# Start of the first input projection: prompt chunk feeds 1 and 2 moved inside the first `pair` of matmul blocks

A Trainium2 kernel in Tile, reviewed for correctness before it was run.

## The reference

~~~python
import jax, jax.numpy as jnp
from jax import lax
import numpy as np
D_MODEL = 1024
BATCH = 1
SEQ = 1024
DEPTH = 2
DEC_BATCH = 8
DEC_SEQ = 8
PAST_LEN = 1024
PAGE_SIZE = 128
CONV_DIM = D_MODEL // 2
CONV_WIDTH = 31
SB_HEADS = 8
SB_HEAD_DIM = 64
SB_DIM = SB_HEADS * SB_HEAD_DIM
SB_BIAS_INIT = -6.0
Q_BLOCK = 128
SC_DIM = D_MODEL // 2
SC_WIDTH = 3
POOL_DIM = D_MODEL // 2
POOL_WINDOWS = (2, 4, 8, 16)
POOL_GROUP = POOL_DIM // len(POOL_WINDOWS)
POOL_MAX = max(POOL_WINDOWS)
FFN_DIM = ((-(-8 * D_MODEL // 3) + 255) // 256) * 256
N_EVEN = (DEPTH + 1) // 2
N_ODD = DEPTH // 2
EPS = 1e-6
kernel_name = "hybrid_conformer_stickbreak_shortconv_pool_decode_step"
def rms_norm(x, g):
    xf = x.astype(jnp.float32)
    y = xf * lax.rsqrt(jnp.mean(xf * xf, axis=-1, keepdims=True) + EPS)
    return (y * g.astype(jnp.float32)).astype(x.dtype)
def layer_norm(x, g, b):
    xf = x.astype(jnp.float32)
    mu = jnp.mean(xf, axis=-1, keepdims=True)
    var = jnp.mean(jnp.square(xf - mu), axis=-1, keepdims=True)
    y = (xf - mu) * lax.rsqrt(var + EPS) * g.astype(jnp.float32) + b.astype(jnp.float32)
    return y.astype(x.dtype)
def causal_depthwise_conv(ext, w):
    c = ext.shape[-1]
    return lax.conv_general_dilated(ext, w[:, None, :].astype(ext.dtype), window_strides=(1,), padding='VALID',
                                    dimension_numbers=('NWC', 'WIO', 'NWC'), feature_group_count=c)
def stick_breaking_attention(q, k, v, bias, q_pos, k_pos):
    n, lq, h, dh = q.shape
    qb = min(Q_BLOCK, lq)
    nb = lq // qb
    scale = dh ** -0.5
    qs = q.reshape(n, nb, qb, h, dh).transpose(1, 0, 2, 3, 4)
    ps = q_pos.reshape(nb, qb)
    bias_f = bias.astype(jnp.float32)[None, :, None, None]
    def block(args):
        qblk, pblk = args
        z = jnp.einsum('nqhd,nkhd->nhqk', qblk, k, preferred_element_type=jnp.float32) * scale + bias_f
        mask = k_pos[None, :] < pblk[:, None]
        log_1m = jnp.where(mask, jax.nn.log_sigmoid(-z), 0.0)
        after = lax.cumsum(log_1m, axis=3, reverse=True) - log_1m
        logw = jnp.where(mask, jax.nn.log_sigmoid(z) + after, -jnp.inf)
        wgt = jnp.exp(logw)
        return jnp.einsum('nhqk,nkhd->nqhd', wgt.astype(v.dtype), v)
    out = lax.map(block, (qs, ps))
    return out.transpose(1, 0, 2, 3, 4).reshape(n, lq, h * dh)
def conformer_sb_mixer(hn, conv_prev, k_past, v_past, start, w_in, conv_w, conv_b, ln_g, ln_b, sb_bias, w_out):
    n, L, _ = hn.shape
    proj = hn @ w_in
    a_val, a_gate, q, k, v = jnp.split(
        proj, [CONV_DIM, 2 * CONV_DIM, 2 * CONV_DIM + SB_DIM, 2 * CONV_DIM + 2 * SB_DIM], axis=-1)
    glu = a_val * jax.nn.sigmoid(a_gate)
    ext = jnp.concatenate([conv_prev, glu], axis=1)
    a = causal_depthwise_conv(ext, conv_w) + conv_b
    a = jax.nn.silu(layer_norm(a, ln_g, ln_b))
    new_conv = ext[:, -(CONV_WIDTH - 1):]
    q = q.reshape(n, L, SB_HEADS, SB_HEAD_DIM)
    k = k.reshape(n, L, SB_HEADS, SB_HEAD_DIM)
    v = v.reshape(n, L, SB_HEADS, SB_HEAD_DIM)
    k_all = jnp.concatenate([k_past, k], axis=1)
    v_all = jnp.concatenate([v_past, v], axis=1)
    q_pos = start + jnp.arange(L, dtype=jnp.int32)
    k_pos = jnp.arange(k_all.shape[1], dtype=jnp.int32)
    b = stick_breaking_attention(q, k_all, v_all, sb_bias, q_pos, k_pos)
    out = jnp.concatenate([a, b], axis=-1) @ w_out
    return out, new_conv, k, v
def shortconv_pool_mixer(hn, sc_prev, pool_prev, start, w_in, sc_w, pool_w, pool_scale, w_out):
    n, L, _ = hn.shape
    proj = hn @ w_in
    gb, gc, xv, u = jnp.split(proj, [SC_DIM, 2 * SC_DIM, 3 * SC_DIM], axis=-1)
    ext = jnp.concatenate([sc_prev, gc * xv], axis=1)
    c = gb * causal_depthwise_conv(ext, sc_w)
    new_sc = ext[:, -(SC_WIDTH - 1):]
    p = POOL_MAX - 1
    pext = jnp.concatenate([pool_prev, u], axis=1)
    cs = jnp.pad(jnp.cumsum(pext.astype(jnp.float32), axis=1), ((0, 0), (1, 0), (0, 0)))
    pos = start + jnp.arange(L, dtype=jnp.int32)
    groups = []
    for gi, w in enumerate(POOL_WINDOWS):
        lo, hi = gi * POOL_GROUP, (gi + 1) * POOL_GROUP
        wsum = cs[:, p + 1:p + 1 + L, lo:hi] - cs[:, p + 1 - w:p + 1 - w + L, lo:hi]
        cnt = jnp.minimum(w, pos + 1).astype(jnp.float32)[None, :, None]
        groups.append(wsum / cnt)
    pooled = jnp.concatenate(groups, axis=-1).astype(u.dtype) - u
    pooled = pooled.reshape(n, L, len(POOL_WINDOWS), POOL_GROUP)
    d = jnp.einsum('nlgc,gcd->nlgd', pooled, pool_w).reshape(n, L, POOL_DIM) * pool_scale
    new_pool = pext[:, -p:]
    out = jnp.concatenate([c, d], axis=-1) @ w_out
    return out, new_sc, new_pool
def swiglu(h, w_in, w_out):
    g, u = jnp.split(h @ w_in, 2, axis=-1)
    return (jax.nn.silu(g) * u) @ w_out
def setup_inputs(seed: int = 0) -> dict:
    key = jax.random.key(seed)
    ks = jax.random.split(key, 32)
    n_pages = PAST_LEN // PAGE_SIZE
    n_pool = (5 * DEC_BATCH * n_pages + 3) // 4
    f32 = jnp.float32
    nrm = lambda k, shape, s: (jax.random.normal(k, shape, f32) * s).astype(f32)
    perm = jax.random.permutation(ks[7], n_pool)
    page_table = perm[:DEC_BATCH * n_pages].reshape(DEC_BATCH, n_pages).astype(jnp.int32)
    e_in = 2 * CONV_DIM + 3 * SB_DIM
    o_in = 3 * SC_DIM + POOL_DIM
    return {
        "x_prompt": nrm(ks[0], (BATCH, SEQ, D_MODEL), 1.0),
        "x_sample": nrm(ks[1], (DEC_BATCH, DEC_SEQ, D_MODEL), 1.0),
        "cache_k": nrm(ks[2], (N_EVEN, n_pool, PAGE_SIZE, SB_HEADS, SB_HEAD_DIM), 1.0),
        "cache_v": nrm(ks[3], (N_EVEN, n_pool, PAGE_SIZE, SB_HEADS, SB_HEAD_DIM), 1.0),
        "state_conformer": nrm(ks[4], (N_EVEN, DEC_BATCH, CONV_WIDTH - 1, CONV_DIM), 0.5),
        "state_shortconv": nrm(ks[5], (N_ODD, DEC_BATCH, SC_WIDTH - 1, SC_DIM), 1.0),
        "state_pool": nrm(ks[6], (N_ODD, DEC_BATCH, POOL_MAX - 1, POOL_DIM), 1.0),
        "page_table": page_table,
        "norm_mix_g": 1.0 + nrm(ks[8], (DEPTH, D_MODEL), 0.02),
        "norm_ffn_g": 1.0 + nrm(ks[9], (DEPTH, D_MODEL), 0.02),
        "norm_final_g": 1.0 + nrm(ks[10], (D_MODEL,), 0.02),
        "w_in_even": nrm(ks[11], (N_EVEN, D_MODEL, e_in), D_MODEL ** -0.5),
        "conv_a_w": nrm(ks[12], (N_EVEN, CONV_WIDTH, CONV_DIM), CONV_WIDTH ** -0.5),
        "conv_a_b": nrm(ks[13], (N_EVEN, CONV_DIM), 0.01),
        "ln_a_g": 1.0 + nrm(ks[14], (N_EVEN, CONV_DIM), 0.02),
        "ln_a_b": nrm(ks[15], (N_EVEN, CONV_DIM), 0.01),
        "sb_bias": SB_BIAS_INIT + nrm(ks[24], (N_EVEN, SB_HEADS), 0.5),
        "w_out_even": nrm(ks[16], (N_EVEN, CONV_DIM + SB_DIM, D_MODEL), (CONV_DIM + SB_DIM) ** -0.5),
        "w_in_odd": nrm(ks[17], (N_ODD, D_MODEL, o_in), D_MODEL ** -0.5),
        "conv_c_w": nrm(ks[18], (N_ODD, SC_WIDTH, SC_DIM), SC_WIDTH ** -0.5),
        "pool_w": nrm(ks[19], (N_ODD, len(POOL_WINDOWS), POOL_GROUP, POOL_GROUP), POOL_GROUP ** -0.5),
        "pool_scale": 1.0 + nrm(ks[20], (N_ODD, POOL_DIM), 0.1),
        "w_out_odd": nrm(ks[21], (N_ODD, SC_DIM + POOL_DIM, D_MODEL), (SC_DIM + POOL_DIM) ** -0.5),
        "w_ffn_in": nrm(ks[22], (DEPTH, D_MODEL, 2 * FFN_DIM), D_MODEL ** -0.5),
        "w_ffn_out": nrm(ks[23], (DEPTH, FFN_DIM, D_MODEL), FFN_DIM ** -0.5),
    }
def reference(x_prompt, x_sample, cache_k, cache_v, state_conformer, state_shortconv, state_pool, page_table,
              norm_mix_g, norm_ffn_g, norm_final_g, w_in_even, conv_a_w, conv_a_b, ln_a_g, ln_a_b, sb_bias,
              w_out_even, w_in_odd, conv_c_w, pool_w, pool_scale, w_out_odd, w_ffn_in, w_ffn_out):
    def trunk(x, start, conv_prev, k_past, v_past, sc_prev, pool_prev):
        h = x
        new_conv, new_k, new_v, new_sc, new_pool = [], [], [], [], []
        for layer in range(DEPTH):
            i = layer // 2
            hn = rms_norm(h, norm_mix_g[layer])
            if layer % 2 == 0:
                mix, c_new, k_new, v_new = conformer_sb_mixer(
                    hn, conv_prev(i), k_past(i), v_past(i), start, w_in_even[i], conv_a_w[i], conv_a_b[i],
                    ln_a_g[i], ln_a_b[i], sb_bias[i], w_out_even[i])
                new_conv.append(c_new)
                new_k.append(k_new)
                new_v.append(v_new)
            else:
                mix, s_new, p_new = shortconv_pool_mixer(
                    hn, sc_prev(i), pool_prev(i), start, w_in_odd[i], conv_c_w[i], pool_w[i], pool_scale[i],
                    w_out_odd[i])
                new_sc.append(s_new)
                new_pool.append(p_new)
            h = h + mix
            h = h + swiglu(rms_norm(h, norm_ffn_g[layer]), w_ffn_in[layer], w_ffn_out[layer])
        y = rms_norm(h, norm_final_g)
        return (y, jnp.stack(new_k), jnp.stack(new_v), jnp.stack(new_conv), jnp.stack(new_sc), jnp.stack(new_pool))
    bp, dt = x_prompt.shape[0], x_prompt.dtype
    y_p, k_p, v_p, conv_p, sc_p, pool_p = trunk(
        x_prompt, 0,
        lambda i: jnp.zeros((bp, CONV_WIDTH - 1, CONV_DIM), dt),
        lambda i: jnp.zeros((bp, 0, SB_HEADS, SB_HEAD_DIM), dt),
        lambda i: jnp.zeros((bp, 0, SB_HEADS, SB_HEAD_DIM), dt),
        lambda i: jnp.zeros((bp, SC_WIDTH - 1, SC_DIM), dt),
        lambda i: jnp.zeros((bp, POOL_MAX - 1, POOL_DIM), dt))
    bs = x_sample.shape[0]
    past_len = page_table.shape[1] * cache_k.shape[2]
    gather = lambda cache, i: cache[i][page_table].reshape(bs, past_len, SB_HEADS, SB_HEAD_DIM)
    y_s, k_s, v_s, conv_s, sc_s, pool_s = trunk(
        x_sample, past_len,
        lambda i: state_conformer[i],
        lambda i: gather(cache_k, i),
        lambda i: gather(cache_v, i),
        lambda i: state_shortconv[i],
        lambda i: state_pool[i])
    return (y_p, y_s, k_p, v_p, k_s, v_s, conv_p, conv_s, sc_p, sc_s, pool_p, pool_s)
_drawn_inputs = setup_inputs
def setup_inputs(seed=0):
    import zlib
    import numpy as np
    out = dict(_drawn_inputs(seed))
    spreads = {}
    factors = {'norm_ffn_g': 2.757,
     'norm_final_g': 24.936,
     'conv_a_b': 4.755,
     'ln_a_g': 3.784,
     'ln_a_b': 8.0,
     'sb_bias': 29.592,
     'pool_scale': 4.523,
     'cache_k': 8.0,
     'cache_v': 8.0}
    for name, (base, spread) in spreads.items():
        noise = np.random.default_rng([zlib.crc32(name.encode()), seed]).standard_normal(out[name].shape)
        drawn = base * np.exp(spread * noise) if base else spread * noise
        out[name] = __import__('jax').numpy.asarray(drawn.astype(out[name].dtype))
    for name, factor in factors.items():
        out[name] = (out[name] * factor).astype(out[name].dtype)
    return out
~~~

## The kernel before

This version passed the check below.

Parts that the change does not touch are left out, as marked.

~~~python
from contextlib import ExitStack
import concourse.bass as bass
import concourse.tile as tile
from concourse import mybir
from concourse._compat import with_exitstack
from concourse.masks import make_identity
F = mybir.dt.float32
FR = mybir.dt.float32r
I32 = mybir.dt.int32
AF = mybir.ActivationFunctionType
OP = mybir.AluOpType
PSUM = bass.MemoryType.PSUM
DRAM = bass.MemoryType.DRAM
D = 1024
SEQ = 1024
NS = 64
T = SEQ + NS
KC = D // 128
FFN = 2816
NF = FFN // 128
CW = 31
EPS = 1e-6
EXT = CW - 1 + SEQ
SCW = 8 + CW - 1
# ... lines 25 to 32 left out
HALF = 512
GA = Grp(0, HALF, (0, 1, 512, 0))
GB = Grp(HALF, T, (0, 2, 288, 0))
GT = Grp(0, T, (0, 1, 512, 0), (1, 2, 288, 512))
# ... lines 37 to 40 left out
def trunk_kernel(ctx, tc, x_prompt, x_sample, cache_k, cache_v, state_conformer, state_shortconv, state_pool,
# ... lines 42 to 46 left out
    consts = ctx.enter_context(tc.tile_pool(name="consts", bufs=1))
    wpool = ctx.enter_context(tc.tile_pool(name="wpool", bufs=3))
    hpool = ctx.enter_context(tc.tile_pool(name="hpool", bufs=1))
    dram = ctx.enter_context(tc.tile_pool(name="dram", bufs=1, space=DRAM))
    ctx.enter_context(tc.manual_schedule())
    x1stack = ExitStack()
    x1p = x1stack.enter_context(tc.tile_pool(name="x1b", bufs=1, side="right"))
    x1 = [x1p.tile([128, 2, GB.n], FR, name=f"x1_{c}") for c in range(KC)]
    gstack = ExitStack()
    tmpbox = [gstack.enter_context(tc.tile_pool(name="tmpg", bufs=4, side="right")), 640]
    def tmp():
        return tmpbox[0].tile([128, tmpbox[1]], F, name="tmp")
    ident = consts.tile([128, 128], F, name="ident")
    make_identity(nc, ident)
    ones = consts.tile([128, 128], F, name="ones")
    dve.memset(ones, 1.0)
    eps = consts.tile([128, 1], F, name="eps")
    dve.memset(eps, EPS)
    par = consts.tile([128, 208], F, name="par")
    CONVW, MIXG, FFNG, FING, CONVB, LNG, LNB, SCWT, PSC = 0, 124, 140, 156, 164, 168, 172, 176, 188
    ss = consts.tile([128, 1152], F, name="ss")
    pool.memset(ss, 0.0)
    rr = consts.tile([128, T], F, name="rr")
    rstd = consts.tile([128, 9], F, name="rstd")
    nw = consts.tile([128, 2, 9], F, name="nw")
    hb = hpool.tile([128, KC, T], F, name="hb")
    park = dram.tile([128, KC, T], F, name="park")
# ... lines 74 to 103 left out
    EVEN = [(j, c) for c in range(4) for j in (0, 1, 2, 3)] + [(4, c) for c in range(4)]
# ... lines 105 to 111 left out
    ODD = [(j, c) for c in range(4) for j in (3, 1, 2, 0)]
# ... lines 113 to 121 left out
    def w_load(upto):
        while nxt[0] < min(upto, len(loads)) and nxt[0] - 4 not in stage:
            i = nxt[0]
            src, kt = loads[i]
            stage[i] = wpool.tile([128, 1024], F, name="stage", bufs=4)
# ... lines 127 to 132 left out
    def w_split(upto):
        while nxt[1] < min(upto, len(seq)):
# ... lines 135 to 137 left out
            hl = wpool.tile([128, 2, 1024], FR, name="hl", bufs=3)
# ... lines 139 to 145 left out
            else:
                sg, su = stage.get(a), stage.get(b)
                if r == 0:
                    sums["a"], sums["b"] = (sums["p"].tile([128, n], F, name=f"sum{n}") for n in (1024, 512))
# ... lines 150 to 164 left out
                else:
                    while parts_:
                        parts_.pop(0)()
                    if r == 2:
                        sums["c"] = sums["p"].tile([128, 512], F, name="sum_c")
                        dve.tensor_tensor(sums["c"], sg[:, hi], sa[:, lo], op=OP.subtract)
                    cut(src=(sb, sg[:, lo]) if r == 1 else (su[:, hi], sg[:, hi]) if r == 2 else (sums["c"],))
                if r == 2:
                    stage.pop(a), stage.pop(b)
                hls[i] = hl.rearrange("p s (f k n) -> p s f k n", f=2, k=4)
            nxt[1] += 1
    wj = [0]
    def w_next(live=0):
        j = wj[0]
        wj[0] += 1
        w_split(j + 3 - live)
        w_load(need(j + 6 - live))
        return hls.pop(j)
    def mm3(g, acc, wh, wl, x, first, last):
        for s, (w, xi) in enumerate(((wh, 0), (wh, 1), (wl, 0))):
            for b, (c0, c1) in enumerate(g.blocks):
                xs, o = (x, 0) if not isinstance(x, tuple) else (x[0], 0) if c0 < x[2] else (x[1], x[2])
                pe.matmul(acc[:, b, :c1 - c0], w, xs[:, xi, c0 - o:c1 - o],
                          start=first and s == 0, stop=last and s == 2)
    def split(dst, src, g=None):
        if g is None:
            act.activation(dst[:, 0], src, AF.Copy)
            dve.tensor_tensor(dst[:, 1], src, f32(dst[:, 0]), op=OP.subtract)
        else:
            act.activation(dst[:, 0], src, AF.Copy, scale=g)
            dve.scalar_tensor_tensor(dst[:, 1], src, g, f32(dst[:, 0]), op0=OP.mult, op1=OP.subtract)
    def add_squares(g, src, first):
        if first:
            act.activation(ss[:, g.cs], src, AF.Square)
            return
        t = tmp()
        act.activation(t[:, :g.n], src, AF.Square)
        pool.tensor_tensor(ss[:, g.cs], ss[:, g.cs], t[:, :g.n], op=OP.add)
    def norm_cols(ps, count, t0, t1):
        m = ps()
        c = slice(t0, t1)
        for t in range(t0, t1):
            pe.matmul(m[:, t:t + 1], ss[:, t * 128:t * 128 + 128], ones[:, 0:1], start=True, stop=True)
        r = rstd[:, c]
        act.activation(r, m[:, c], AF.Sqrt, bias=eps, scale=1.0 / count)
        dve.tensor_scalar(nw[:, 0, c], m[:, c], 1.0 / count, EPS, op0=OP.mult, op1=OP.add)
        dve.reciprocal(r, r)
        dve.tensor_tensor(nw[:, 1, c], r, r, op=OP.mult)
        dve.tensor_tensor(nw[:, 1, c], nw[:, 1, c], nw[:, 0, c], op=OP.mult)
        dve.tensor_scalar(nw[:, 1, c], nw[:, 1, c], -0.5, 1.5, op0=OP.mult, op1=OP.add)
        dve.tensor_tensor(r, r, nw[:, 1, c], op=OP.mult)
    def norm_a(g, ps, count, dg=None):
        norm_cols(ps, count, g.t0, g.t1)
        k = g.t1 - g.t0
        dg = tmp() if dg is None else dg
        dve.tensor_tensor(dg[:, :k * 128].rearrange("p (t n) -> p t n", t=k),
                          ident[:, None, :].to_broadcast([128, k, 128]),
                          rstd[:, g.t0:g.t1, None].to_broadcast([128, k, 128]), op=OP.mult)
        return dg
    def spread(g, ps, src, scale):
        for c0 in range(0, g.n, 512):
            c1 = min(c0 + 512, g.n)
            m = ps()
            pe.matmul(m[:, :c1 - c0], ones, src[:, c0:c1], start=True, stop=True)
            act.activation(rr[:, g.c0 + c0:g.c0 + c1], m[:, :c1 - c0], AF.Copy, scale=scale)
    def norm_b(g, ps, dg):
        spread(g, ps, dg, 1.0)
    def scaled(g, dst, acc):
        for a, d, r in parts(g, acc, dst, rr[:, g.cs]):
            dve.tensor_tensor(d, a, r, op=OP.mult)
    def added(g, dst, acc):
        for a, d in parts(g, acc, dst):
            dve.tensor_tensor(d, a, d, op=OP.add)
    post = []
    late = []
    def flush():
        todo = post + late
        post.clear()
        late.clear()
        for f in todo:
            f()
    K0 = list(range(KC))
    def block(g, a, h, x, ks=K0, mid=None, slot=None):
        for i, k in enumerate(ks):
            if i == 4 and mid:
                mid()
            if slot and i in (2, 4, 6):
                slot()
            mm3(g, a, h[:, 0, k], h[:, 1, k], x[k], k == ks[0], k == ks[-1])
    def pair(g, accs, x, ks, hooks, slot=None, skew=0, early=None):
        st = ((accs(), w_next()), (accs(), w_next(1)))
        for i in range(KC + skew):
            for (a, h), j in zip(st, (i, i - skew)):
                if 0 <= j < KC:
                    k = ks[j]
                    mm3(g, a, h[:, 0, k], h[:, 1, k], x[k], j == 0, j == KC - 1)
            if early and i == KC - 1:
                early(st[0][0])
            if i < skew:
                continue
            for f in hooks.get(k, []):
                f()
            if slot and j < KC - 1:
                slot()
        return st[0][0], st[1][0]
    flow = []
    def bg():
        while flow:
            try:
                next(flow[0])
                return
            except StopIteration:
                flow.pop(0)
    def drain():
        while flow:
            for piece in flow[0]:
                assert piece is not None
            flow.pop(0)
    def run_in(g, accs, x, evacs, hooks, ks=K0, tail=(lambda: None,) * 2):
        a0, a1 = pair(g, accs, x, K0, hooks)
        evacs[0](a0)
        evacs[1](a1)
        for i, e in enumerate(evacs[2:]):
            h = w_next()
            a = accs()
            end = i == len(evacs) - 3
            block(g, a, h, x, ks if end else K0, flush)
            if end:
                tail[0]()
            e(a)
            if end:
                tail[1]()
        flush()
    lowq = []
    def low(n=0):
        while len(lowq) > n:
            lowq.pop(0)()
    def prep(g, x, n, gain, squares=False):
        o, i = x[n][:, :, :g.n], hb[:, n, g.cs]
        act.activation(o[:, 0], i, AF.Copy, scale=gain)
        if squares:
            add_squares(g, i, n == 0)
        lowq.append(lambda: dve.scalar_tensor_tensor(o[:, 1], i, gain, f32(o[:, 0]), op0=OP.mult, op1=OP.subtract))
    def mix_operand(g, x, ks):
        for c in ks:
            split(x[c][:, :, :g.n], hb[:, c, g.cs])
            sp.dma_start(hb[:, c, g.cs], park[:, c, g.cs])
    def run_out(g, accs, x, gcol, ks=K0, slot=lambda: None, then=None):
        then = then or (g, x)
        def fin(n, a):
            added(g, hb[:, n, g.cs], a)
            add_squares(g, hb[:, n, g.cs], n == 0)
        a0, a1 = pair(g, accs, x, ks, {ks[0]: [flush]}, slot)
        fin(0, a0)
        fin(1, a1)
        for n in range(2, 6):
            slot()
            h = w_next()
            a = accs()
            block(g, a, h, x, ks, slot=slot)
            fin(n, a)
        slot()
        a0, a1 = pair(g, accs, x, K0, {k: [lambda k=k: prep(*then, k, pc(gcol + k)), lambda: low(0)]
                                       for k in range(6)}, slot, skew=2, early=lambda a: fin(6, a))
        w_split(wj[0] + 3)
        for n, a in ((6, a0), (7, a1)):
            if n == 7:
                fin(n, a)
            prep(*then, n, pc(gcol + n))
            low(1)
        low()
    def norm_hooks(g, ps, count=D, at=(4, 6)):
        box = {}
        def fa():
            box["d"] = norm_a(g, ps, count)
        return {at[0]: [fa], at[1]: [lambda: norm_b(g, ps, box["d"])]}
    def out_block(g, a, h, i, hh, first=True, last=True):
        for k in range(2):
            mm3(g, a, h[:, 0, k, i * 128:i * 128 + 128], h[:, 1, k, i * 128:i * 128 + 128], hh[:, k],
                first and k == 0, last and k == 1)
    def out_both(g, accs, hh, fin, slot, ready=lambda: None):
        a, h = {}, {}
        for n0 in (0, 4):
            for n, part in ((0, 0), (1, 0), (2, 0), (0, 1), (1, 1), (3, 0), (2, 1), (3, 1)):
                if (n, part) == (0, part):
                    h[part] = w_next(part)
                    if part and n0 == 0:
                        ready()
                if part == 0:
                    a[n] = accs()
                out_block(g, a[n], h[part], n, hh[part], part == 0, part == 1)
# ... lines 356 to 362 left out
    def run_ffn(g, accs, ps, hidp, x, last, sig=False, slot=lambda: None, forms=None, plain=NF,
                free=lambda: None, hw=None, both=True):
        G = NF // 2
# ... lines 366 to 384 left out
        def to_hid(f):
            if f // 2 not in hid:
                hid[f // 2] = hidp.tile([128, 2, 2, hw or n], FR, name="hid")[:, :, :, :n]
# ... lines 388 to 411 left out
        def strassen(f):
# ... lines 413 to 430 left out
            G_, U, P = tmp(), tmp(), tmp()
# ... lines 432 to 484 left out
    pt = consts.tile([1, 64], I32, name="pt")
# ... lines 486 to 488 left out
    brow = consts.tile([128, 2], F, name="brow")
    bh = consts.tile([128, 2, 8], F, name="bh")
    late8 = consts.tile([128, 8], F, name="late8")
    early = consts.tile([128, 8], F, name="early")
    sel = consts.tile([128, 64], F, name="sel")
    halo = consts.tile([128, 4, CW - 1], F, name="halo")
    ip = consts.tile([128, 8], I32, name="ip")
    ij = consts.tile([128, 8], I32, name="ij")
    def attention_constants():
        sp.dma_start(pt, page_table.rearrange("b (o n) -> o (b n)", o=1))
        for i in range(2):
            sp.dma_start(brow[64 * i:64 * i + 64, 0:1],
                         bass.AP(tensor=sb_bias.tensor, offset=sb_bias.offset, ap=[[1, 8], [0, 8], [1, 1]]))
        sp.dma_start(bh[:, 0], bass.AP(tensor=sb_bias.tensor, offset=sb_bias.offset, ap=[[0, 128], [1, 8]]))
        dve.tensor_scalar(brow[:, 1:2], brow[:, 0:1], -1.0, None, op0=OP.mult)
        dve.tensor_scalar(bh[:, 1], bh[:, 0], -1.0, None, op0=OP.mult)
        pool.iota(ip, pattern=[[0, 8]], base=0, channel_multiplier=1)
        pool.iota(ij, pattern=[[1, 8]], base=0, channel_multiplier=0)
        dve.tensor_scalar(ip, ip, 7, None, op0=OP.bitwise_and)
        dve.tensor_tensor(late8, ij, ip, op=OP.is_ge)
        dve.tensor_tensor(early, ij, ip, op=OP.is_lt)
        dve.tensor_copy(sel[0:64], ident[0:64, 0:64])
        dve.tensor_copy(sel[64:128], ident[64:128, 64:128])
    astack = ExitStack()
    x1ap = astack.enter_context(tc.tile_pool(name="x1a", bufs=1, side="right"))
    x1a = [x1ap.tile([128, 2, GA.n], FR, name=f"x1a_{c}") for c in range(KC)]
    pstack = ExitStack()
    mp = pstack.enter_context(tc.tile_pool(name="mp", bufs=2, space=PSUM))
    accstack = ExitStack()
    accbox = {}
    def acc_pool(g, bufs):
        accstack.close()
        accbox["p"] = accstack.enter_context(tc.tile_pool(name=f"acc{g.c0}_{g.n}", bufs=bufs, space=PSUM))
        accbox["g"] = g
    def accs():
        return accbox["p"].tile([128, len(accbox["g"].blocks), 512], F, name="acc")
    def ms():
        return mp.tile([128, 512], F, name="m")
    acc_pool(GA, 3)
    kstack = ExitStack()
    kp_ = kstack.enter_context(tc.tile_pool(name="kpool", bufs=1))
    kall = kp_.tile([128, 4, T], F, name="kall")
    qall = hb[:, 4:8]
    aall = hb[:, 0:4]
    ststack = ExitStack()
    st = ststack.enter_context(tc.tile_pool(name="start", bufs=1, side="right"))
    pr1 = st.tile([128, 128], F, name="pr1")
    pr2 = st.tile([128, 128], F, name="pr2")
    xt = {}
    def load_x(hf, t, c0=0, c1=512):
        c = slice(hf * 512 + c0, hf * 512 + c1)
        if c0 == 0:
            xt[hf, t] = st.tile([128, D // 2], F, name="xt", bufs=10)
        if t < 8:
            sp.dma_start(xt[hf, t][:, c0:c1], x_prompt[0, t * 128:t * 128 + 128, c])
        else:
            sp.dma_start(xt[hf, t][:64], x_sample.rearrange("b q c -> (b q) c")[:, c])
    act.activation(eps, eps, AF.Copy)
    act.dma_start(pr2[0:16], norm_mix_g.rearrange("l (c p) -> (l c) p", p=128))
    for t in range(4):
        load_x(0, t, 0, 128)
    w_load(2)
    for t in range(4):
        load_x(0, t, 128, 512)
    for t in range(4):
        load_x(1, t)
    w_load(3)
    for src, c0, n in ((norm_ffn_g.rearrange("l (c p) -> (l c) p", p=128), FFNG, 16),
                       (norm_final_g.rearrange("(c p) -> c p", p=128), FING, 8),
                       (conv_a_b.rearrange("l (c p) -> (l c) p", p=128), CONVB, 4),
                       (ln_a_g.rearrange("l (c p) -> (l c) p", p=128), LNG, 4),
                       (ln_a_b.rearrange("l (c p) -> (l c) p", p=128), LNB, 4),
                       (conv_c_w[0].rearrange("j (c p) -> (j c) p", p=128), SCWT, 12),
                       (pool_scale.rearrange("l (c p) -> (l c) p", p=128), PSC, 4)):
        sp.dma_start(pr2[c0 - 124:c0 - 124 + n], src)
    sp.dma_start(pr1[:124], conv_a_w[0].rearrange("j (c p) -> (j c) p", p=128))
    m = ms()
    pe.transpose(m[:, 0:16], pr2[:16], ident[:16, :16])
    dve.tensor_copy(par[:, MIXG:MIXG + 16], m[:, 0:16])
    def rest():
        m = ms()
        pe.transpose(m[:, 0:124], pr1[:124], ident[:124, :124])
        pe.transpose(m[:, 124:192], pr2[:68], ident[:68, :68])
        dve.tensor_copy(par[:, 0:MIXG], m[:, 0:MIXG])
        dve.tensor_copy(par[:, FFNG:192], m[:, FFNG:192])
    def feed(g, x, c):
        hf, cc = divmod(c, 4)
        for t0 in range(g.t0, g.t1, 4):
            m = ms()
            for t in range(t0, min(t0 + 4, g.t1)):
                n = 128 if t < 8 else 64
                pe.transpose(m[:, (t - t0) * 128:(t - t0) * 128 + n], xt[hf, t][:n, cc * 128:cc * 128 + 128],
                             ident[:n, :n])
            n = 512 if t0 < 8 else 64
            if t0 == 4:
                act.activation(hb[:, c, t0 * 128:t0 * 128 + n], m[:, :n], AF.Copy)
            else:
                dve.tensor_copy(hb[:, c, t0 * 128:t0 * 128 + n], m[:, :n])
        sp.dma_start(park[:, c, g.cs], hb[:, c, g.cs])
        prep(g, x, c, pc(MIXG + c), squares=True)
        low(0 if c == KC - 1 else 1)
    feed(GA, x1a, 0)
    w_split(2)
    feed(GA, x1a, 1)
    feed(GA, x1a, 2)
    hooks = {c - 3: [lambda c=c: feed(GA, x1a, c)] for c in range(3, KC)}
    hooks[5] = [rest]
    a0, a1 = pair(GA, accs, x1a, K0, hooks)
    raw = [tmp(), tmp()]
    for a, o in parts(GA, a0, raw[0]):
        act.activation(o, a, AF.Copy)
    for a, o in parts(GA, a1, raw[1]):
        dve.tensor_copy(o, a)
    for hf in range(2):
        for t in range(4, 9):
            load_x(hf, t)
    attention_constants()
    def tok(ap):
        return ap.rearrange("p (b q) -> p b q", b=8)
    glu_done = set()
    held = {}
    rowp = {}
    def rescaled(g, t, a):
        if a is None:
            dve.tensor_tensor(t[:, :g.n], t[:, :g.n], rr[:, g.cs], op=OP.mult)
        else:
            scaled(g, t[:, :g.n], a)
    def ev_av(g, c):
        def f(a, t=None):
            held["v"] = tmp() if t is None else t
            rescaled(g, held["v"], a)
        return f
    def ev_ag(g, c):
        def f(a, s=None):
            t, s = held.pop("v"), tmp() if s is None else s
            rescaled(g, s, a)
            act.activation(s[:, :g.n], s[:, :g.n], AF.Sigmoid)
            o = aall[:, c]
            pool.tensor_tensor(o[:, g.cs], t[:, :g.n], s[:, :g.n], op=OP.mult)
            def g2():
                if g is GA:
                    act.activation(halo[:, c], o[:, HALF - (CW - 1):HALF], AF.Copy)
                else:
                    crow = rowp["crow"]
                    m = ms()
                    n0 = SEQ - (CW - 1)
                    pe.transpose(m[:T - n0, 0:128], o[:, n0:T], ident)
                    act.activation(crow[:T - n0, c * 128:c * 128 + 128], m[:T - n0, 0:128], AF.Copy)
                    if c == 3:
                        sp.dma_start(conv_p[0, 0], crow[0:CW - 1])
                        for b in range(8):
                            sp.dma_start(conv_s[0, b, CW - 1 - 8:], crow[CW - 1 + 8 * b:CW - 1 + 8 * b + 8])
                glu_done.add((g.c0, c))
            post.append(g2)
        return f
    def rows_out(g, src, dst_p, dst_s, hp):
        kt = tmp().rearrange("p (t c) -> p t c", t=5)
        m = ms()
        for t in range(4):
            pe.transpose(m[:, t * 128:t * 128 + 128], src[:, t * 128:t * 128 + 128], ident)
        act.activation(kt[:, 0:4], m.rearrange("p (t c) -> p t c", t=4), AF.Copy)
        if g is GB:
            m = ms()
            pe.transpose(m[:64, 0:128], src[:, 512:576], ident)
            act.activation(kt[:64, 4], m[:64, 0:128], AF.Copy)
        c = slice(hp * 128, hp * 128 + 128)
        sp.dma_start(dst_p.rearrange("a b (t p) h d -> p (a b t) (h d)", p=128)[:, g.t0:g.t0 + 4, c], kt[:, 0:4])
        if g is GB:
            sp.dma_start(dst_s.rearrange("a b q h d -> (a b q) (h d)")[:, c], kt[:64, 4])
    def ev_q(g, hp):
        return lambda a: scaled(g, qall[:, hp, g.cs], a)
    def ev_k(g, hp):
        def f(a):
            scaled(g, kall[:, hp, g.cs], a)
            post.append(lambda: rows_out(g, kall[:, hp, g.cs], k_p, k_s, hp))
        return f
    def ev_v(g, hp):
        def f(a):
            t = tmp()
            scaled(g, t[:, :g.n], a)
            post.append(lambda: rows_out(g, t, v_p, v_s, hp))
        return f
    OFF = 5
    def conv_a(ep, cp):
        g, last = GA, []
        for c in range(4):
            while (g.c0, c) not in glu_done:
                yield None
            a = aall[:, c, g.cs]
            ext = ep.tile([128, CW - 1 + HALF], F, name="ext")
            a2 = ep.tile([128, HALF], F, name="a2", bufs=2)
            acc = cp.tile([128, 512], F, name="cacc", bufs=2)
            pool.memset(ext[:, 0:CW - 1], 0.0)
            act.activation(ext[:, CW - 1:], a, AF.Copy)
            def otap(j):
                t = a2 if j == 0 else ep.tile([128, HALF], F, name="tapb", bufs=2)
                act.activation(t, ext[:, j:j + HALF], AF.Copy, scale=pc(CONVW + j * 4 + c))
                if j:
                    pool.tensor_tensor(a2, a2, t, op=OP.add)
            yield 1
            for j in range(OFF, CW):
# ... lines 690 to 704 left out
    def conv_b(ep, cp):
        stc = {}
        def load_state(c):
            stc[c] = ep.tile([128, 2, 128], F, name="stc", bufs=2)
# ... lines 709 to 712 left out
        for c in range(4):
            assert (GB.c0, c) in glu_done
            a, s = aall[:, c, HALF:SEQ], tok(aall[:, c, SEQ:T])
            ext = ep.tile([128, CW - 1 + HALF + 8 * SCW], F, name="ext")
            es = ext[:, CW - 1 + HALF:].rearrange("p (b r) -> p b r", b=8)
            acc = cp.tile([128, 512], F, name="cacc")
# ... lines 719 to 734 left out
            LATE = 6
            todo = list(range(0, 8, 2))
            new = ep.tile([128, 8, 8], F, name="snew")
# ... lines 738 to 791 left out
    def attention(g):
        i0, i1 = g.t0, g.t0 + 4
        NKEY = 128 * i1
        units = [(h, i) for h in range(8) for i in range(i1 - 1, i0 - 1, -1)]
        with ExitStack() as es_:
            pa = es_.enter_context(tc.tile_pool(name=f"pa{g.c0}", bufs=1))
            zp = es_.enter_context(tc.tile_pool(name=f"zp{g.c0}", bufs=1, space=PSUM, side="right"))
            op_ = es_.enter_context(tc.tile_pool(name=f"op{g.c0}", bufs=1, space=PSUM, side="right"))
            qz = [pa.tile([128, HALF], FR, name=f"qz{i}") for i in range(2)]
# ... lines 801 to 803 left out
            def operands(h):
                hp, hh = divmod(h, 2)
                r, o = slice(hh * 64, hh * 64 + 64), slice(64 - hh * 64, 128 - hh * 64)
                k = kt_[h] = pa.tile([128, NKEY], FR, name="kt", bufs=2)
                q = qa[h] = pa.tile([128, HALF], FR, name="qa", bufs=2)
# ... lines 809 to 816 left out
            def load_v(h):
                vrow[h] = pa.tile([128, i1, 64], F, name="vrow", bufs=2)
                sp.dma_start(vrow[h], v_p[0, 0].rearrange("(t p) h d -> p t h d", p=128)[:, 0:i1, h])
            bt, qt, wt = {}, {}, {}
            def s1(u):
# ... lines 822 to 826 left out
                z = zp.tile([128, 1 if g is GA else 2, 512], F, name="z2")
# ... lines 828 to 831 left out
                q = qt[u] = pa.tile([128, NKEY], F, name="q2", bufs=2)
                be = bt[u] = pa.tile([128, NKEY], F, name="be", bufs=2)
# ... lines 834 to 847 left out
            def s3(u):
                i = units[u][1]
                be = bt.pop(u)
                w = wt[u] = pa.tile([128, i1, 128], F, name="wt")
# ... lines 852 to 857 left out
            def s4(u):
# ... lines 859 to 861 left out
                o = op_.tile([64, 128], F, name="o2")
# ... lines 863 to 891 left out
    def sample():
        units = [(bp, kb, b2) for bp in range(4) for kb in range(3) for b2 in range(2)]
        kpages = [(2 * bp + b2) * 8 + 3 * kb + i for bp, kb, b2 in units for i in range((3, 3, 2)[kb])]
        NK = 1032
        NB = (384, 384, 264)
        with ExitStack() as es_:
            sa = es_.enter_context(tc.tile_pool(name="sa", bufs=1))
            zp = es_.enter_context(tc.tile_pool(name="zps", bufs=1, space=PSUM, side="right"))
            op_ = es_.enter_context(tc.tile_pool(name="ops", bufs=1, space=PSUM, side="right"))
            kst = {}
            KP = 6
            def load_k(upto):
                while len(kst) < min(upto, 64):
                    j = kpages[len(kst)]
                    kst[j] = sa.tile([128, 512], F, name="kst", bufs=KP)
                    page_to(kst[j], cache_k, j)
            qb = sa.tile([128, 2, 576], FR, name="qb")
            pool.memset(f32(qb), 0.0)
            vnew = sa.tile([128, 512], F, name="vnew")
# ... lines 911 to 921 left out
            def load_v(upto):
                while nv[0] < min(upto, 32):
                    i = nv[0]
                    nv[0] += 1
                    vst[i] = sa.tile([128, 2, 512], F, name="vst", bufs=2)
# ... lines 927 to 929 left out
            def trans(u, pr, i):
# ... lines 931 to 933 left out
                if i == 0:
                    load_k(kpages.index(j) + n)
                    kth[u, pr] = sa.tile([128, 2, 2, 384], FR, name="kth", bufs=2)
# ... lines 937 to 952 left out
            def score(u, pr):
                bp, kb, b2 = units[u]
                if pr == 0:
                    z[u] = zp.tile([128, 512], F, name="z")
# ... lines 957 to 963 left out
            def score_b(u):
# ... lines 965 to 967 left out
                if b2 == 0:
                    zs[bp] = sa.tile([128, 384], F, name="zs")
# ... lines 970 to 972 left out
                if b2 == 1:
                    if kb == 0:
                        bet[bp] = sa.tile([128, NK], F, name="bet")
                        qf[bp] = sa.tile([128, NK], F, name="qf")
# ... lines 977 to 990 left out
            def weights_b(bp):
                b, q = bet[bp], qf.pop(bp)
                dve.tensor_tensor(b[:, 0:NK - 1], b[:, 0:NK - 1], q[:, 1:NK], op=OP.mult)
                wx[bp] = sa.tile([128, 128], F, name="wx")
# ... lines 995 to 998 left out
            def weights_t(bp):
                def part(c0, n):
                    if c0 == 0:
                        wts[bp] = sa.tile([128, 9, 128], F, name="wts")
# ... lines 1003 to 1015 left out
            def pv(i):
                bp, b2, k = vpages[i]
                if k == 0:
                    osum[bp] = op_.tile([64, 512], F, name="o")
# ... lines 1020 to 1053 left out
            while s < len(steps) or chain or pvq or fins:
# ... lines 1055 to 1087 left out
                yield 2
    def in_proj(g, x, first, slot):
        evs = [(ev_av, ev_ag, ev_q, ev_k, ev_v)[j](g, c) for j, c in EVEN]
        for i in range(first, len(evs)):
            h = w_next()
            a = accs()
            if i == first and first:
                box = {}
                block(g, a, h, x, mid=lambda: box.setdefault("d", norm_a(g, ms, D)))
                held_back = a
                continue
            elif i == first + 1 and first:
                block(g, a, h, x)
                norm_b(g, ms, box["d"])
                evs[first](held_back)
                evs[i](a)
                for j in range(2):
# ... lines 1105 to 1114 left out
    def flow_ab():
        while "start" not in phase:
            yield None
        with tc.tile_pool(name="conv", bufs=1) as ep, \
                tc.tile_pool(name="cacc", bufs=1, space=PSUM, side="right") as cp:
# ... lines 1120 to 1126 left out
    def slot_a():
        t, turn[0] = turn[0] - 6, turn[0] + 1
        if 0 <= t < 2 * KC and t % 2 == 0:
            feed(GB, x1, t // 2)
        if t == 2 * KC + 3:
            phase["d"] = norm_a(GB, ms, D)
# ... lines 1133 to 1136 left out
        bg()
    in_proj(GA, x1a, 2, slot_a)
    astack.close()
    acc_pool(GB, 2)
# ... lines 1141 to 1143 left out
    rowp["crow"] = rstack.enter_context(tc.tile_pool(name="crowp", bufs=1, side="right")).tile(
# ... lines 1145 to 1150 left out
    hidp = hstack.enter_context(tc.tile_pool(name="hid0", bufs=2, side="right"))
    knew = hstack.enter_context(tc.tile_pool(name="knewp", bufs=1, side="right")).tile([128, 4, NS], F, name="knew")
    act.activation(knew, kall[:, :, SEQ:T], AF.Copy)
    def flow_c():
        yield from attention(GB)
        kstack.close()
        with tc.tile_pool(name="convb", bufs=1) as ep, \
                tc.tile_pool(name="caccb", bufs=1, space=PSUM, side="right") as cp:
# ... lines 1159 to 1195 left out
    def to_mixer(hh):
        assert not sq and not jobs
        def ready():
            nonlocal x1
            gstack.close()
            r1p = r1stack.enter_context(tc.tile_pool(name="r1", bufs=1, side="right"))
            x1 = [(x1[c], r1p.tile([128, 2, GB.n], FR, name=f"x1t_{c}"), HALF) for c in range(KC)]
            tmpbox[:] = [tstack.enter_context(tc.tile_pool(name="tmps", bufs=3, side="right")), 1152]
        def fin(n, a):
# ... lines 1205 to 1207 left out
            add_squares(GB, hb[:, n, GB.cs], n == 0)
            low(2)
        out_both(GB, accs, hh, fin, slot_f, ready)
        low()
        assert not ahead
    def make_forms(g, fp, gcol):
# ... lines 1214 to 1216 left out
        xs = [fp.tile([128, 3 * w2], F, name=f"xs{k}") for k in range(4)]
        tt = [[fp.tile([128, 2, g.n], FR, name=f"tt{k}_{i}") for i in range(2)] for k in range(4)]
# ... lines 1219 to 1253 left out
    with tc.tile_pool(name="hid0b", bufs=2) as hidp:
        fstack = ExitStack()
        fp = sums["p"] = fstack.enter_context(tc.tile_pool(name="forms", bufs=1))
        forms, jobs = make_forms(GB, fp, FFNG)
        ahead = []
        def early():
            fstack.close()
            for n in range(KC):
                def f(n=n, x=x1[n]):
                    o, i, gain = x[:, :, :HALF], hb[:, n, GA.cs], pc(MIXG + 8 + n)
                    act.activation(o[:, 0], i, AF.Copy, scale=gain)
                    lowq.append(lambda: dve.scalar_tensor_tensor(o[:, 1], i, gain, f32(o[:, 0]), op0=OP.mult,
                                                                 op1=OP.subtract))
                    low(2)
                ahead.append(f)
        def slot_f():
# ... lines 1270 to 1279 left out
    UX = 15 + SEQ
    with tc.tile_pool(name="mx", bufs=1) as mx:
        st2 = mx.tile([128, 2, 512], F, name="st2")
# ... lines 1283 to 1285 left out
        pws = mx.tile([128, 4, 128], F, name="pws")
        sp.dma_start(pws, pool_w[0].rearrange("g c d -> c g d"))
        pwp = mx.tile([128, 2, 4, 128], FR, name="pwp")
# ... lines 1289 to 1291 left out
        rowc = mx.tile([128, 512], F, name="rowc")
        rowu = mx.tile([128, 512], F, name="rowu")
# ... lines 1294 to 1305 left out
        def ev_xv(c):
            def f(a):
# ... lines 1308 to 1310 left out
                def f2():
                    pool.tensor_tensor(g[:, :T], g[:, :T], t[:, :T], op=OP.mult)
                    ext = mx.tile([128, 2 + SEQ + 80], F, name="ext1")
# ... lines 1314 to 1337 left out
        def ev_u(c):
            def f(a):
                t = tmp()
                scaled(GT, t[:, :T], a)
                def f2():
                    ux = mx.tile([128, UX + 8 * 23], F, name="ux")
# ... lines 1344 to 1357 left out
                    e = mx.tile([128, UX + 8 * 23], F, name="e")
# ... lines 1359 to 1378 left out
                    pp = mx.tile([128, 2, T], FR, name="pp")
# ... lines 1380 to 1391 left out
        KS = [4, 5, 6, 7, 0, 1, 2, 3]
        xa, xb = [x[0] for x in x1], [x[1] for x in x1]
        hooks = norm_hooks(GT, ms)
        hooks[6].append(lambda: split(pwp, pws))
        run_in(GT, accs, x1, evs, hooks, ks=KS,
               tail=(lambda: mix_operand(GA, xa, KS[:1]), lambda: mix_operand(GA, xa, KS[1:7])))
        mix_operand(GA, xa, KS[-1:])
    x1h = ExitStack()
    xp = x1h.enter_context(tc.tile_pool(name="x1h", bufs=1))
    W2 = GB.n // 2
    b2 = [xp.tile([128, 2, GB.n], FR, name=f"b2_{k}") for k in range(4)]
    b1 = [xp.tile([128, 2, W2], FR, name=f"b1_{k}") for k in range(4)]
    tstack.close()
    tmpbox[:] = [tstack.enter_context(tc.tile_pool(name="tmpo", bufs=2, side="right")), 576]
    acc_pool(GB, 3)
    fstack = ExitStack()
    sums["p"] = fstack.enter_context(tc.tile_pool(name="sums1", bufs=1))
# ... lines 1409 to 1423 left out
    def forms_a(ep):
        for _ in range(3):
            yield 1
        dg = norm_a(GA, ms, D, ep.tile([128, 1024], F, name="fa"))
# ... lines 1428 to 1432 left out
        for k in range(4):
            fa, fb = (ep.tile([128, 1024], F, name=n) for n in ("fa", "fb"))
# ... lines 1435 to 1465 left out
    with tc.tile_pool(name="fab", bufs=1) as ep:
# ... lines 1467 to 1478 left out
    fp = fstack.enter_context(tc.tile_pool(name="forms1", bufs=1))
    tmpbox[:] = [ystack0.enter_context(tc.tile_pool(name="tmph", bufs=4, side="right")), 640]
    hidp1 = ystack0.enter_context(tc.tile_pool(name="hid1", bufs=2, side="right"))
    xs = [fp.tile([128, 2 * GB.n], F, name=f"xs{k}") for k in range(4)]
    L, R = slice(0, W2), slice(W2, GB.n)
# ... lines 1484 to 1497 left out
    def free_a():
        def piece(o, i):
            act.activation(o[:, 0], i, AF.Copy)
            low(1)
            lowq.append(lambda: lows(o, i))
        for k in range(4):
            seam.append(lambda k=k: piece(b2[k], xs[k][:, 0:GB.n]))
            seam.append(lambda k=k: piece(b1[k], parts_b(k)[2]))
        def last_part(k):
            if k == 0:
                rest_b["t"] = hidp1.tile([128, 2, 2, GB.n], FR, name="hid").rearrange(
                    "p a s (b n) -> p (a s) b n", b=2)
            piece(rest_b["t"][:, k], parts_b(k)[3])
        def job(k):
            low()
            b21, b22, b11, b12 = parts_b(k)
            fast = k < 2
            t3 = b12 if k > 1 else fp.tile([128, W2], F, name="t3", bufs=2)
# ... lines 1516 to 1525 left out
    def go_on():
        if len(lowq) > 2 or not seam:
            low(max(len(lowq) - 1, 0))
        elif seam:
            seam.pop(0)()
# ... lines 1531 to 1555 left out
    def last_a1(hh):
        out_both(GA, accs, hh, lambda n, a: added(GA, hb[:, n, GA.cs], a), go_on)
        assert not seam
        for k in range(4):
            rest_b["f"](k)
        low()
    def rows_a():
        gh = []
        for i in range(2):
            gh.append(fp.tile([128, 2 * GB.n], F, name=f"xs{2 + i}")[:, 0:512])
# ... lines 1566 to 1573 left out
        for t in range(4):
            for i in range(2):
# ... lines 1576 to 1578 left out
                y = fp.tile([128, 2 * GB.n], F, name=f"xs{i}")[:, 0:512]
# ... lines 1580 to 1584 left out
    YB = ((0, 256), (256, 576))
    def to_y(hh):
        accstack.close()
        yp = ystack.enter_context(tc.tile_pool(name="yp", bufs=1))
        blkp = ystack.enter_context(tc.tile_pool(name="blkp", bufs=6, space=PSUM))
        y = yp.tile([128, 5, D], F, name="y")
        gall = yp.tile([128, D], F, name="gall")
        sp.dma_start(gall, bass.AP(tensor=norm_final_g.tensor, offset=norm_final_g.offset, ap=[[0, 128], [1, D]]))
        h0, h1 = w_next(), w_next(1)
        def item(q):
            blk, n = divmod(q, 8)
            c0, c1 = YB[blk]
            a = blkp.tile([128, 512], F, name="blk")[:, :c1 - c0]
# ... lines 1598 to 1639 left out
        LAG = 2
# ... lines 1641 to 1656 left out
_INS = ['x_prompt', 'x_sample', 'cache_k', 'cache_v', 'state_conformer', 'state_shortconv', 'state_pool', 'page_table',
        'norm_mix_g', 'norm_ffn_g', 'norm_final_g', 'w_in_even', 'conv_a_w', 'conv_a_b', 'ln_a_g', 'ln_a_b', 'sb_bias',
        'w_out_even', 'w_in_odd', 'conv_c_w', 'pool_w', 'pool_scale', 'w_out_odd', 'w_ffn_in', 'w_ffn_out']
_OUTS = [((1, 1024, 1024), 'float32'), ((8, 8, 1024), 'float32'),
# ... lines 1661 to 1665 left out
def kernel(**inputs):
# ... lines 1667 to 1673 left out
    for name in _INS:
        a = _np.ascontiguousarray(inputs[name])
        arrays[f"in_{name}_dram"] = a
        args.append(nc.dram_tensor(f"in_{name}_dram", a.shape, _mybir.dt.from_np(a.dtype), kind="ExternalInput").ap())
    for i, (shape, dtype) in enumerate(_OUTS):
        dt = _mybir.dt.from_np(_np.dtype(dtype))
        args.append(nc.dram_tensor(f"out_{i}_dram", shape, dt, kind="ExternalOutput").ap())
# ... lines 1681 to 1685 left out
~~~

## The change

The change shortens the head of the kernel by starting the first projection matmuls as soon as chunk 0 of the prompt is transposed and split. Feed 1 now runs from a one-shot `"first"` hook after the first `mm3` of `pair`. Feed 2 is placed ahead of feed 3 in the hooks of chunk 0. A `low()` after feed 0 issues the low half of chunk 0 at once, since no later feed precedes its first use.

~~~diff
--- before.py
+++ after.py
@@ -257,8 +257,10 @@
             for (a, h), j in zip(st, (i, i - skew)):
                 if 0 <= j < KC:
                     k = ks[j]
                     mm3(g, a, h[:, 0, k], h[:, 1, k], x[k], j == 0, j == KC - 1)
+                for f in hooks.pop("first", []):
+                    f()
             if early and i == KC - 1:
                 early(st[0][0])
             if i < skew:
                 continue
@@ -587,12 +589,13 @@
         sp.dma_start(park[:, c, g.cs], hb[:, c, g.cs])
         prep(g, x, c, pc(MIXG + c), squares=True)
         low(0 if c == KC - 1 else 1)
     feed(GA, x1a, 0)
+    low()
     w_split(2)
-    feed(GA, x1a, 1)
-    feed(GA, x1a, 2)
     hooks = {c - 3: [lambda c=c: feed(GA, x1a, c)] for c in range(3, KC)}
+    hooks[0].insert(0, lambda: feed(GA, x1a, 2))
+    hooks["first"] = [lambda: feed(GA, x1a, 1)]
     hooks[5] = [rest]
     a0, a1 = pair(GA, accs, x1a, K0, hooks)
     raw = [tmp(), tmp()]
     for a, o in parts(GA, a0, raw[0]):
~~~

## The check

The check is the build for the chip, then a run in the instruction-level simulator with its race detector on. The run must end, and the outputs must be finite and agree with the reference within bounds. The ways it can end:

A. it passes
B. a data race: two accesses to the same memory (SBUF, PSUM or DRAM) that nothing orders, a PSUM bank conflict among them
C. a semaphore race: a wait that different increments can meet, or an increment or clear that is not ordered with a wait and can change what the wait sees
D. deadlock or hang: instructions wait on each other for ever, whether the build finds the cycle, the simulator stops, or the run times out
E. NaN or inf turns up in an output or on the way
F. wrong values: finite, but they differ from the reference by more than the check allows
G. a read of memory that was never written or still holds another tile's data, or an access out of bounds
H. the build refuses the kernel: no space, an operand or instruction that the hardware rules do not allow, or a check of the builder such as low-precision accumulation
I. the chip stops the program with an error

## The review, before the run

The kernel runs under `tc.manual_schedule()`, so the emission order matters on each engine. Tile derives the waits from that order. The main risk is a matmul traced before the write of its operand.

**Low halves of `x1a`.** `prep` writes `o[:, 0]` at once and queues the `o[:, 1]` write in `lowq`. `feed` ends with `low(0 if c == KC - 1 else 1)`, which leaves one closure queued. With Lc the queued write of chunk c, the new order is:
- feed(0) leaves L0, and the new `low()` emits it before any matmul.
- i=0: `mm3` on a0 reads `x1a[0]`, which is complete. The `"first"` hook runs feed(1) and leaves L1. `mm3` on a1 again reads only chunk 0.
- `hooks[0]`: feed(2) emits L1, then feed(3) emits L2.
- i=1 reads `x1a[1]`, already written. `hooks[1]`: feed(4) emits L3.
- i=2 reads `x1a[2]`, already written. `hooks[2]`: feed(5) emits L4.
- i=3 and i=4 read chunks 3 and 4. feed(6) in `hooks[3]` emits L5. feed(7) in `hooks[4]` emits L6 and L7.
- i=5 to 7 find everything written.

Without the added `low()`, L0 would be emitted after its reader. With it, every write is traced before its read. This is the place that deserves the least trust, and it closes.

**The hook mechanism.** `hooks.pop("first", [])` sits in the inner loop and fires once, after the first `mm3`. Other callers pass dictionaries, since `hooks.get(k, [])` was already required, and they have no such key. `k` is not overwritten by the hook. `hooks[0]` exists because `range(3, KC)` starts at 3, and `insert(0, ...)` puts feed 2 before feed 3. `hooks[5] = [rest]` adds a separate key and replaces nothing.

**PSUM.** `acc_pool(GA, 3)` gives one bank per accumulator, and a0 and a1 use two of the three. The transposes write tiles from `mp` with two buffers. A GA feed takes one `m`, evacuated by the DVE copy inside the same feed, so the third user waits only on earlier work. The transposes between matmuls of an open group use other banks, so their flags do not clear the accumulators' bits. The earlier version already interleaved feeds 3 to 7 in this way.

**Weights.** `w_split(2)` stays after feed 0. `w_next()` for j=0 calls `w_split(3)` and `w_load(need(6))`; for j=1 with `live=1` it asks for the same bounds. These now precede feeds 1 and 2. Three `hl` tiles fit `bufs=3`. The `stage` guard `nxt[0] - 4 not in stage` still holds back a load until the old tile has been split. ACT and GpSimd may wait for stage 2 before working on feed 1, but `w_load(3)` was issued earlier on SP. SP loads that wait for splits 0 and 1 depend on earlier instructions only. No backward dependency appears, so no cycle.

**Sums of squares.** The feed order is still 0 to 7. Chunk 0 writes `ss` through `first`, and later chunks add on GpSimd. `tmp` has four buffers and each use is short. The norm is computed later, after all feeds.

**Input tiles.** Eight of the ten `xt` buffers are live during `pair`. Loads for tiles 4 to 8 still come after `pair`, hence after all GA feeds. `pr2` and `par[:, MIXG:...]` are ready before feed 0.

**Park stores.** Each reads `hb[:, c, g.cs]` after the copy in the same feed. The projection results are evacuated to `raw`, and later writes to `hb` follow in program order.

**Numerics.** Each accumulator still adds chunks 0 to 7 in order with the same three products, and the split arithmetic is unchanged.

**What is not shown.** The bodies of `w_load`, `w_split` and `need` are partly elided, but their calls see the same counters as before.

Chances: A 95%, B 1%, C 0.5%, D 1%, E 0.3%, F 0.7%, G 0.8%, H 0.6%, I 0.1%.

Forecast: A

## The result

The version passed the check.

## An earlier try

An earlier version of this change read memory that it had not written, or went out of bounds:

~~~text
RuntimeError: Attempt to read data for sbuf tensor x1a_0_111 (id: 32) accessed memory that's uninitialized
~~~

From that version to this one:

~~~diff
--- before.py
+++ after.py
@@ -584,18 +584,19 @@
             n = 512 if t0 < 8 else 64
             if t0 == 4:
                 act.activation(hb[:, c, t0 * 128:t0 * 128 + n], m[:, :n], AF.Copy)
             else:
                 dve.tensor_copy(hb[:, c, t0 * 128:t0 * 128 + n], m[:, :n])
         sp.dma_start(park[:, c, g.cs], hb[:, c, g.cs])
         prep(g, x, c, pc(MIXG + c), squares=True)
         low(0 if c == KC - 1 else 1)
     feed(GA, x1a, 0)
+    low()
     w_split(2)
     hooks = {c - 3: [lambda c=c: feed(GA, x1a, c)] for c in range(3, KC)}
     hooks[0].insert(0, lambda: feed(GA, x1a, 2))
     hooks["first"] = [lambda: feed(GA, x1a, 1)]
     hooks[5] = [rest]
     a0, a1 = pair(GA, accs, x1a, K0, hooks)
     raw = [tmp(), tmp()]
     for a, o in parts(GA, a0, raw[0]):
         act.activation(o, a, AF.Copy)
~~~

## Which parts matter

Each of these was run through the same check:

- the change without its part at lines 261 to 261 (from `if early and i == KC - 1:`) of the kernel before: was refused by the build ("  line 1682, in kernel: with _tile.TileContext(nc) as tc:")
- the change without its part at lines 591 to 595 (from `w_split(2)`) of the kernel before: passed the check

## Why

The riskiest place is the low half of each operand tile. `mm3` reads `xs[:, xi, ...]` with xi = 0, 1, 0, so even the first call on a chunk reads both halves. `prep` writes `o[:, 0]` at once but puts the `o[:, 1]` write into `lowq`. A read traced before that write has no earlier write to wait for.

Call the queued write of chunk c Lc. `feed` ends with `low(0 if c == KC - 1 else 1)`, which leaves the newest write queued. The order in the passing version is:

- feed(0) leaves L0, and the added `low()` emits it. The first `mm3` then reads a full `x1a[0]`.
- The `"first"` hook runs feed(1). L1 stays queued, and the other `mm3` of i = 0 reads only chunk 0.
- `hooks[0]` runs feed(2), which emits L1, and feed(3), which emits L2.
- `hooks[1]` emits L3, `hooks[2]` emits L4, and `hooks[3]` emits L5. feed(7) in `hooks[4]` ends with `low(0)` and emits L6 and L7.

Chunk c is read at i = c, so L0 is traced before the loop starts and each later low half at least one trip before its reader.

The earlier try decides this point. It differed only in lacking `low()` after `feed(GA, x1a, 0)`. There, feed(1)'s `low(1)` finds [L0, L1] and emits L0, but feed(1) runs after the first `mm3`. The second product of that call reads `x1a[0][:, 1]` before its write. The tool reported exactly that tile: "Attempt to read data for sbuf tensor x1a_0_111 ... that's uninitialized". In the old order feeds 1 and 2 ran before `pair`, so feed(1) drained L0 in time without a separate call.

The second place is the hook itself. `hooks.pop("first", [])` runs feed(1) once, because later pops return the empty list. Had the entry been read without removal, feed(1) would repeat on every inner step and add chunk 1's squares to `ss` again. That variant was not run.

When the `pop` was left out and the rest kept, feed(1) was never issued and nothing wrote `x1a[1]`. The build refused that kernel. The printed line shows only the traceback at `with _tile.TileContext(nc) as tc:`. A tile that is read but never written is the likely cause, yet the line does not state it.

The run without the part at lines 591 to 595 restores the old feed order. The `pop` then finds no key and does nothing. It passed, so the hook is inert for a dictionary without the key. It does not show that `low()` could be dropped from the new order; the earlier try shows the opposite.

PSUM is safe because the accumulators come from `acc_pool(GA, 3)` and the transposes from the pool `mp`, so they are different tiles. Each accumulator for GA has one block of 512 fp32, one bank. Trainium's PSUM page says a first matmul clears written-bits over one bank and the quadrants it writes. A transpose into an `m` tile therefore leaves the open group of a0 alone. Within a GA feed, the one `m` is evacuated by `dve.tensor_copy` before the feed ends.

The sums of squares stay in chunk order: chunk 0 overwrites `ss` and chunks 1 to 7 add to it. Each accumulator still sums k = 0 to 7 with the same three products.

What the evidence does not settle: `w_load` and `w_split` are partly left out and the body of `need` is not shown, so only the pass itself shows that calling `w_next` before feeds 1 and 2 causes no cycle of waits. No run shows whether the start became shorter.

## On a chip

The pass shows nothing about the time gained at the start of the kernel on a chip. The Trainium skill's page "TensorE: Matmul & The Clock Gate" says the array starts at half clock and that transposes do not count as busy in the same way, so the effect of interleaving transposes with the first matmuls must be measured. That rests on the skill page; no chip run is shown.

## The review in hindsight

The review was right, and the deciding step was tracing `lowq` feed by feed instead of only checking that each feed precedes its reader. It singled out the right place: "Without the added `low()`, L0 would be emitted after its reader." The earlier try confirms this, down to the tile `x1a_0`.

Its check of the `"first"` key also held. The run with the old feed order shows the `pop` is harmless for a dictionary that lacks the key.

Its weight section was necessarily thinner, since parts of the bodies are left out. It compared the bounds passed by the two `w_next` calls and found no backward dependency. The pass agrees, but no run isolates that point.

## What to carry to other kernels

When work is moved so that a consumer starts earlier, look for writes that are deferred in a queue and drained as a side effect of the next producer call. List for each consumer the call that drains its write, and drain explicitly before the consumer where the call that used to do it now comes later. Check the first trip separately, because here it was the one that lost its lead. When a call is moved into a hook, check that the hook fires exactly once, since a hook that never fires leaves its tile unwritten.
